# A change to a kernel

A Trainium2 kernel in Tile. Each change is traced through the code before it is run; then its result is given, and at the end why.

## The inputs

From the reference program:

~~~python
D_MODEL = 2048
BATCH = 1
SEQ = 256
DEPTH = 2
POOL_WINDOWS = (2, 4, 8, 16)
N_POOL_GROUPS = len(POOL_WINDOWS)
POOL_GROUP_DIM = D_MODEL // N_POOL_GROUPS
HEAD_DIM = 128
N_HEADS = D_MODEL // HEAD_DIM
DILATED_BRANCHES = ((128, 1), (512, 4), (2048, 16))
ATTN_BLOCK = 128
D_FF = 128 * ((8 * D_MODEL // 3 + 127) // 128)
CONV_WIDTH = 3
N_A_LAYERS = DEPTH // 2
N_B_LAYERS = DEPTH - N_A_LAYERS
DEEPNORM_ALPHA = (2.0 * DEPTH) ** 0.25
DEEPNORM_BETA = (8.0 * DEPTH) ** -0.25
LN_EPS = 1e-5
NEG_INF = -1e30
kernel_name = "yoco_pool_dilated_attn_convffn_deepnorm"
_drawn_inputs = setup_inputs
def setup_inputs(seed: int = 0) -> dict:
    key = jax.random.key(seed)
    ks = jax.random.split(key, 20)
    f32 = jnp.float32
    D, G, C, F = D_MODEL, N_POOL_GROUPS, POOL_GROUP_DIM, D_FF
    def nrm(k, shape, scale):
        return jax.random.normal(k, shape, f32) * scale
    return {
        "x": nrm(ks[0], (BATCH, SEQ, D), 1.0),
        "pool_w_in": nrm(ks[1], (N_A_LAYERS, D, D), D ** -0.5),
        "pool_w_grp": nrm(ks[2], (N_A_LAYERS, G, C, C), C ** -0.5),
        "pool_scale": 1.0 + nrm(ks[3], (N_A_LAYERS, D), 0.1),
        "pool_w_out": nrm(ks[4], (N_A_LAYERS, D, D), D ** -0.5 * DEEPNORM_BETA),
        "attn_w_q": nrm(ks[5], (N_B_LAYERS, D, D), D ** -0.5),
        "attn_w_o": nrm(ks[6], (N_B_LAYERS, D, D), D ** -0.5 * DEEPNORM_BETA),
        "shared_w_k": nrm(ks[7], (D, D), D ** -0.5),
        "shared_w_v": nrm(ks[8], (D, D), D ** -0.5 * DEEPNORM_BETA),
        "ffn_w_up": nrm(ks[9], (DEPTH, D, 2 * F), D ** -0.5 * DEEPNORM_BETA),
        "ffn_conv_w": nrm(ks[10], (DEPTH, CONV_WIDTH, 2 * F), CONV_WIDTH ** -0.5),
        "ffn_conv_b": nrm(ks[11], (DEPTH, 2 * F), 0.02),
        "ffn_w_down": nrm(ks[12], (DEPTH, F, D), F ** -0.5 * DEEPNORM_BETA),
        "ln1_g": 1.0 + nrm(ks[13], (DEPTH, D), 0.02),
        "ln1_b": nrm(ks[14], (DEPTH, D), 0.02),
        "ln2_g": 1.0 + nrm(ks[15], (DEPTH, D), 0.02),
        "ln2_b": nrm(ks[16], (DEPTH, D), 0.02),
    }
def setup_inputs(seed=0):
    import zlib
    import numpy as np
    out = dict(_drawn_inputs(seed))
    spreads = {}
    factors = {'ffn_conv_b': 8.0}
    for name, (base, spread) in spreads.items():
        noise = np.random.default_rng([zlib.crc32(name.encode()), seed]).standard_normal(out[name].shape)
        drawn = base * np.exp(spread * noise) if base else spread * noise
        out[name] = __import__('jax').numpy.asarray(drawn.astype(out[name].dtype))
    for name, factor in factors.items():
        out[name] = (out[name] * factor).astype(out[name].dtype)
    return out
~~~

## The kernel

This version passes the check below. Parts that the changes do not touch are left out, as marked.

~~~python
import math
from contextlib import ExitStack
import concourse.bass as bass
import concourse.tile as tile
from concourse import mybir
from concourse._compat import with_exitstack
from concourse.masks import make_identity
F32 = mybir.dt.float32
F32R = mybir.dt.float32r
I32 = mybir.dt.int32
AF = mybir.ActivationFunctionType
OP = mybir.AluOpType
AX = mybir.AxisListType
D = 2048
T = 256
P = 128
NQ = 4
FF = 5504
NF = FF // P
ALPHA = 4.0 ** 0.25
EPS = 1e-5
SP_AHEAD = 3
WARM = 5
WARM2 = 2
LD_AHEAD = 5
NEG = -1e30
@with_exitstack
def trunk(ctx: ExitStack, tc: tile.TileContext, x, pool_w_in, pool_w_grp, pool_scale, pool_w_out,
# ... lines 29 to 31 left out
    V, A, PE = nc.vector, nc.scalar, nc.tensor
    ctx.enter_context(tc.manual_schedule())
    const = ctx.enter_context(tc.tile_pool(name="const", bufs=1))
    rawp = ctx.enter_context(tc.tile_pool(name="rawp", bufs=3))
    wp = ctx.enter_context(tc.tile_pool(name="wp", bufs=SP_AHEAD + 1))
    xcp = ctx.enter_context(tc.tile_pool(name="xcp", bufs=7))
    hp = ctx.enter_context(tc.tile_pool(name="hp", bufs=5))
    lnp = ctx.enter_context(tc.tile_pool(name="lnp", bufs=1))
    psp = ctx.enter_context(tc.tile_pool(name="psp", bufs=8, space=bass.MemoryType.PSUM))
    def bank(nm):
        return psp.tile([P, 512], F32, name=nm, tag="ps")
    units = []
    state = {"loaded": 0, "split": 0, "done": 0}
    raw, wh, wl = {}, {}, {}
    pending, before = [], {}
    def pieces(i, nk):
        return [slice(k, k + 1) for k in range(nk)] if i < 4 else [slice(0, nk)]
    def do_load(i, part=None):
        src = units[i][0]
        if src is None:
            return
        nk, n = src.shape[0] // P, src.shape[1]
        if not part:
            raw[i] = rawp.tile([P, nk, n], F32, name=f"raw{i}", tag="raw")
        rows = src.rearrange("(k p) n -> p k n", p=P)
        ks = pieces(i, nk)
        for s in ks if part is None else ks[1:] if part else ks[:1]:
            nc.sync.dma_start(raw[i][:, s], rows[:, s])
    def do_split(i):
        if len(units[i]) > 3:
            return split_sums(i, units[i][3])
        r = raw.pop(i)
        shape = [P, r.shape[1], r.shape[2]]
        wh[i] = wp.tile(shape, F32R, name=f"wh{i}", tag="wh")
        wl[i] = wp.tile(shape, F32R, name=f"wl{i}", tag="wl")
        for j, s in enumerate(pieces(i, r.shape[1])):
            A.copy(wh[i][:, s], r[:, s])
            V.tensor_tensor(wl[i][:, s], r[:, s], wh[i][:, s].bitcast(F32), OP.subtract)
            if i == 0 and j == 0:
                x_quad(0, (1,))
    B1, B2, N1, N2 = slice(0, 2), slice(2, 4), slice(0, 256), slice(256, 512)
    def split_sums(i, kind):
        h = wh[i] = wp.tile([P, 4, 512], F32R, name=f"wh{i}", tag="wh")
        l = wl[i] = wp.tile([P, 4, 512], F32R, name=f"wl{i}", tag="wl")
# ... lines 76 to 92 left out
    def ahead(i):
        while state["loaded"] < min(len(units), i + LD_AHEAD + 1):
            do_load(state["loaded"])
            state["loaded"] += 1
        n = max(0, min(i - 1, SP_AHEAD) if i > 2 else 0)
        while state["split"] < min(len(units), i + n + 1):
            do_split(state["split"])
            state["split"] += 1
    def later(n, fn):
        if n == 0:
            fn()
        else:
            pending.append([n, fn])
    def run_units(upto):
        while state["done"] < upto:
# ... lines 108 to 118 left out
            for p in ready:
                p[1]()
            if post is not None:
                post()
            state["done"] += 1
    XW = T + 2
    def mm_quad(xq, ps, first, last, mode, mid, shifted):
        def go(h, l):
# ... lines 127 to 135 left out
            for i, (k, m) in enumerate(order):
                c = slice(m * P, (m + 1) * P)
                st, sp = first and k == 0, last and k == nk - 1
                if mode == "ab":
                    PE.matmul(ps[m], h[:, k, c], q[:, k, :, :T], start=st, stop=False)
                    PE.matmul(ps[m][:, :T], l[:, k, c], q[:, k, 0, :T], start=False, stop=sp and not shifted)
                else:
                    PE.matmul(ps[m][:, :n], h[:, k, c], q[:, k, 0, :n], start=st, stop=False)
                    PE.matmul(ps[m][:, :n], h[:, k, c], q[:, k, 1, :n], start=False, stop=False)
                    PE.matmul(ps[m][:, :n], l[:, k, c], q[:, k, 0, :n], start=False, stop=sp and not shifted)
                if sp and shifted:
                    PE.matmul(ps[m][:, :T], neg1, ST["cs"], start=False, stop=True)
                if mid is not None and i == 7:
                    mid()
        return go
    def group(w, r0s, c0, ncol, xqs, post, mode="ab", mids=(), shifted=False):
        ps = []
        for j, (r0, nr) in enumerate(r0s):
            last = j == len(r0s) - 1
            units.append((w[r0:r0 + nr, c0:c0 + ncol],
                          mm_quad(xqs[j], ps, j == 0, last, mode, mids[j] if j < len(mids) else None, shifted),
                          (lambda: post(ps)) if last else None))
    def group_tm(w, r0s, c0, ncol, xqs, post, apart=False, seven=(), early=None):
        ps, held = [], []
        def leave():
            early(*ps[2:4])
        def opened():
            ps.extend([bank("t0"), bank("t1")])
            if seven:
                ps.extend([bank("s2"), bank("s3")])
        opening, closing = (min(seven), max(seven)) if seven else (None, None)
        def mk_seven(kind, j):
            fst, fin, op, cl = j == 0, j == len(r0s) - 1, j == opening, j == closing
            def go(h, l):
                if kind == "a" and fst:
                    opened()
                x, sums = xqs[j](), seven[j]()
                def a(k, t):
                    return lambda hl, kk: x[:, k + kk, hl, t * P:t * P + P]
                def sm(i):
                    return lambda hl, kk: sums[i][hl][:, kk, :]
# ... lines 177 to 190 left out
        def go_t(h, l, q, t, j, to=None, c=slice(0, 512)):
            nk = h.shape[1]
            s = slice(t * P, t * P + P)
            to = ps[t] if to is None else to
            for k in range(nk):
                xh, xl = q[:, k, 0, s], q[:, k, 1, s]
                PE.matmul(to, xh, h[:, k, c], start=j == 0 and k == 0, stop=False)
                PE.matmul(to, xh, l[:, k, c], start=False, stop=False)
                PE.matmul(to, xl, h[:, k, c], start=False, stop=j == len(r0s) - 1 and k == nk - 1)
        def mk(j):
            def go(h, l):
# ... lines 202 to 205 left out
                held.append((h, l, xqs[j]()))
                if not apart:
                    for t in range(2):
                        go_t(*held[-1], t, j)
                    return
                go_t(*held[-1], 0, j)
                if j == len(r0s) - 1:
                    post(0, ps[0])
                    for half in range(2):
# ... lines 215 to 219 left out
        def done():
            if not apart:
                post(0, ps[0])
                if len(seven) < len(r0s):
                    post(1, ps[1])
                else:
                    post(1, ps[1], 0)
                for y, z in ST.pop("onto", ()):
                    nc.gpsimd.dma_start(y, z, accum_op=OP.add)
        for j, (r0, nr) in enumerate(r0s):
            src = w[r0:r0 + nr, c0:c0 + ncol]
            if j in seven:
                end = None if j < closing else leave if j < len(r0s) - 1 else lambda: (leave(), done())
                units.append((src, mk_seven("a", j), None, "a"))
                units.append((None, mk_seven("b", j), end, "b"))
                continue
            units.append((src, mk(j), done if j == len(r0s) - 1 else None))
    def quad_tile(nm):
        return xcp.tile([P, 4, 2, XW], F32R, name=nm, tag="xc")
    def lo_part(dst, src, n):
        V.tensor_tensor(dst[:, 0:n, 1, :T], src, dst[:, 0:n, 0, :T].bitcast(F32), OP.subtract)
    def split_act(dst, src):
        n = src.shape[1]
        A.copy(dst[:, 0:n, 0, :T], src)
        lo_part(dst, src, n)
    rows4 = [(512 * j, 512) for j in range(4)]
    pools = {}
    H, XC, XP, ST = {}, {}, {}, {}
    vec, cvec, gbx = [], [], {}
    ident = const.tile([P, P], F32, name="ident")
    onesd = const.tile([P, P], F32, name="onesd")
    neg1 = const.tile([P, P], F32R, name="neg1")
    ones4 = const.tile([P, P], F32R, name="ones4")
    epst = const.tile([P, 1], F32, name="epst")
    inv = const.tile([P, 1, 16], F32, name="inv")
    cnt = const.tile([P, 3, P], F32, name="cnt")
    negm = const.tile([P, 3, P], F32, name="negm")
    xsrcs = [lambda j=j: XC[j] for j in range(4)]
    psrcs = [lambda j=j: XP[j] for j in range(4)]
    def resid_last(c, first, lay, which, after):
        def post(ps):
            for m in range(4):
# ... lines 262 to 270 left out
            if c == 0:
                s = fold(H[0], None, "S0", F32R)
                later(1, lambda: shift(s, first, lay, which))
            elif c < 3:
                n = 3 if c == 1 and not first else 1
                later(n, lambda: stats(c))
                later(n + 1, lambda: xp(c, lay, which))
            else:
                folds(3)
                xp(3, lay, which)
                later(1, lambda: chain(ps[0], lay, which, after))
        return post
    def square(q, m):
        if m == 0:
            ST["sq"] = lnp.tile([P, 4, T], F32, name="sq", tag="sq")
        A.activation(ST["sq"][:, m:m + 2], H[q][:, m:m + 2], AF.Square)
    def fold(src, acc, nm, dt=F32):
        t2 = lnp.tile([P, 2, T], F32, name="fold2", tag="fold2")
        V.tensor_tensor(t2, src[:, 0:2, :], src[:, 2:4, :], OP.add)
        t1 = lnp.tile([P, T], dt, name=nm, tag=nm if acc is None and dt == F32 else "f1")
        V.tensor_tensor(t1, t2[:, 0, :], t2[:, 1, :], OP.add)
        if acc is None:
            return t1
        V.tensor_tensor(acc, acc, t1, OP.add)
        return acc
    def folds(q):
        ST["S"] = fold(H[q], ST["S"], "S")
        ST["Q"] = fold(ST["sq"], ST["Q"], "Q")
    def stats(q):
        square(q, 0)
        square(q, 2)
        folds(q)
    def shift(s, first, lay, which):
        ps = bank("shift")
        PE.matmul(ps[:, :T], ones4, s, start=True, stop=True)
        cs = lnp.tile([P, T], F32R, name="cs", tag="cs")
# ... lines 307 to 310 left out
        def one():
            V.tensor_tensor(H[0], H[0], cb, OP.subtract)
            if first:
                pre(1)
            stats(0)
        def two():
            xp(0, lay, which)
            if first:
                pre(2)
                pre(3)
        def pre(q):
            V.scalar_tensor_tensor(H[q], H[q], ALPHA, cb, op0=OP.mult, op1=OP.subtract)
        later(1, one)
        later(2, two)
    def xp(q, lay, which):
        g0 = 32 * which
        XP[q] = t = quad_tile("xp")
        for m in range(4):
            g = vec[lay][:, g0 + 4 * q + m:g0 + 4 * q + m + 1]
            A.activation(t[:, m, 0, :T], H[q][:, m, :], AF.Copy, scale=g)
            V.scalar_tensor_tensor(t[:, m, 1, :T], H[q][:, m, :], g, t[:, m, 0, :T].bitcast(F32),
                                   op0=OP.mult, op1=OP.subtract)
        A.copy(t[:, :, :, T:], gbx[lay, which][:, 4 * q:4 * q + 4].bitcast(F32))
    def chain(ps, lay, which, after):
        PE.matmul(ps[:, :T], onesd, ST["S"], start=True, stop=True)
        PE.matmul(ps[:, T:], onesd, ST["Q"], start=True, stop=True)
        rm = lnp.tile([P, 4, T], F32, name="rm", tag="sq")
# ... lines 338 to 341 left out
        A.activation(var, var, AF.Sqrt, bias=epst)
# ... lines 343 to 346 left out
        def norm(q):
            V.tensor_tensor(H[q], H[q], rb, OP.mult)
            V.tensor_tensor(H[q], H[q], mb, OP.subtract)
        def affine(q):
            XC[q] = quad_tile("xc")
            for m in range(4):
                j = 4 * q + m
                A.activation(H[q][:, m, :], H[q][:, m, :], AF.Identity,
                             scale=vec[lay][:, g0 + j:g0 + j + 1], bias=vec[lay][:, g0 + 16 + j:g0 + 17 + j])
            A.copy(XC[q][:, :, 0, :T], H[q])
        def lo(q):
            lo_part(XC[q], H[q], 4)
            if after is not None:
                later((8, 11, 14, 17)[q], lambda: after(q))
        norm(0)
        for q in range(4):
            if q > 0:
                later(1 + q, lambda q=q: lo(q - 1))
            later(1 + q, lambda q=q: affine(q))
            if q < 3:
                later(1 + q, lambda q=q: norm(q + 1))
        later(5, lambda: lo(3))
    def norm_evac(ps, nb, dst):
        wgb = lnp.tile([P, 4, 2], F32, name="wgb", tag="wgb", bufs=2)
        for m in range(nb):
            A.copy(wgb[:, m, :], ps[m][:, T:XW])
        for m0 in range(0, nb, 2):
            ts = [(m, dst(m)) for m in range(m0, min(nb, m0 + 2))]
            for m, t in ts:
                V.tensor_tensor(t, ps[m][:, :T], ST["rs"], OP.mult)
            for m, t in ts:
                V.scalar_tensor_tensor(t, ST["mr"], wgb[:, m, 0:1], t, op0=OP.mult, op1=OP.subtract)
                A.activation(t, t, AF.Identity, scale=-1.0, bias=wgb[:, m, 1:2])
    def turns(mark, n, nb):
        a, b = units[mark:mark + n], units[mark + n:mark + n + nb]
        units[mark:mark + n + nb] = a[:n - 1] + b[:1] + a[n - 1:] + b[1:]
    def add_last(w, rows, srcs, first, lay, which, after=None):
        for c in range(4):
            group(w, rows, 512 * c, 512, srcs, resid_last(c, first, lay, which, after),
                  mode="a" if c == 3 else "ab", shifted=c > 0 and not first)
    PADW = 16
    pooled_q, mixed_q = {}, {}
    def pool_post(g):
        def post(ps):
            pp = pools["pool"]
            w = 2 << g
            p = pools["pb"][g % 2]
            for m in range(4):
                A.copy(p[:, m, PADW:], ps[m][:, :T])
                if g < 3:
                    V.tensor_tensor(p[:, m, PADW:], p[:, m, PADW:], ps[m][:, T:], OP.add)
            cur, lo, sh = p, 0, 1
            while sh < w:
                nxt = pp.tile([P, 4, PADW + T], F32, name="sw", tag="sw", bufs=2)
                V.tensor_tensor(nxt[:, :, lo + sh:], cur[:, :, lo + sh:], cur[:, :, lo:PADW + T - sh], OP.add)
                cur, lo, sh = nxt, lo + sh, 2 * sh
            po = pp.tile([P, 4, PADW + T], F32, name="po", tag="sw", bufs=2)[:, :, :T]
            n = w - 1
            e = pp.tile([P, 4, 16], F32, name="edge", tag="edge", bufs=2)
            V.tensor_tensor(e[:, :, :n], cur[:, :, PADW:PADW + n], inv[:, :, :n].to_broadcast([P, 4, n]), OP.mult)
            V.tensor_tensor(po[:, :, :n], e[:, :, :n], p[:, :, PADW:PADW + n], OP.subtract)
            V.scalar_tensor_tensor(po[:, :, n:], cur[:, :, PADW + n:], 1.0 / w, p[:, :, PADW + n:],
                                   op0=OP.mult, op1=OP.subtract)
            def two():
                pooled_q[g] = quad_tile("pooled")
                split_act(pooled_q[g], po)
            later(1, two)
        return post
    def grp_post(g):
        def post(ps):
            mixed_q[g] = t = quad_tile("mixed")
            for m in range(4):
                sc = vec[0][:, 64 + 4 * g + m:65 + 4 * g + m]
                A.activation(t[:, m, 0, :T], ps[m][:, :T], AF.Copy, scale=sc)
                V.scalar_tensor_tensor(t[:, m, 1, :T], ps[m][:, :T], sc, t[:, m, 0, :T].bitcast(F32),
                                       op0=OP.mult, op1=OP.subtract)
        return post
    XIN = {}
    def x_quad(q, halves=(0, 1)):
        xin = XIN
        if halves[0] == 0:
            H[q] = hp.tile([P, 4, T], F32, name="h", tag="h")
            XC[q] = quad_tile("xc")
        for half in halves:
            ps = bank("xT")
            for kk in range(2):
                for t in range(2):
                    k = 2 * half + kk
                    PE.transpose(ps[:, kk * T + t * P:kk * T + t * P + P], xin[q, t][:, k * P:(k + 1) * P], ident)
            pv2 = ps.rearrange("p (k t) -> p k t", k=2)
            s = slice(2 * half, 2 * half + 2)
            A.copy(XC[q][:, s, 0, :T], pv2)
            V.tensor_tensor(XC[q][:, s, 1, :T], pv2, XC[q][:, s, 0, :T].bitcast(F32), OP.subtract)
            before.setdefault(min(q + 1, 3), []).append(lambda s=s, pv2=pv2: A.copy(H[q][:, s, :], pv2))
    def add_in(g, mids=()):
        group(pool_w_in[0], rows4, 512 * g, 512, xsrcs, pool_post(g), mode="a" if g == 3 else "ab", mids=mids)
    def add_grp(g):
        group(pool_w_grp[0, g], [(0, 512)], 0, 512, [lambda: pooled_q[g]], grp_post(g), mode="a")
    marks = []
    add_in(3, mids=[lambda q=q: x_quad(q) for q in (1, 2, 3)])
    add_in(2)
    add_grp(3)
    add_in(1)
    add_grp(2)
    add_in(0)
    add_grp(1)
    mark = len(units)
    add_last(pool_w_out[0], [(512 * j, 512) for j in (3, 2, 1, 0)], [lambda j=j: mixed_q[j] for j in (3, 2, 1, 0)],
             True, 0, 0, after=lambda q: to_tokens(q))
    outs = units[mark:]
    del units[mark:]
    units.extend(outs[:2])
    add_grp(0)
    units.extend([outs[2], outs[4], outs[3]] + outs[5:])
    marks.append(len(units))
    def ffn(lay):
        w_up, w_dn = ffn_w_up[lay], ffn_w_down[lay]
        gq, gates, xs = {}, {}, {}
        chunks = [(0, 3), (3, 6), (6, 8), (8, 11)]
        every = (0, 1, 2, 3)
        sevens = {q: every for q in range(8)}
        sevens[0] = sevens[3] = (2, 3)
        sets = {0: "C", 1: "A", 2: "B", 3: "C", 4: "A", 5: "B", 6: "A", 7: "B", 9: "A"}
        if lay == 1:
            sevens[9] = (0, 2)
        else:
            del sevens[7]
        free, done, own_at = {}, {}, {}
        def pads():
            u = pools["ffn"].tile([P, 4, 2 + T], F32, name="u", tag="t4")
            V.memset(u[:, :, 0:2], 0.0)
            return u
        def evac(ps, nb, mode):
            u = pads()
            if mode == "x":
                norm_evac(ps, nb, lambda m: u[:, m, 2:])
                return u
            for m in range(nb):
                A.copy(u[:, m, 2:], ps[m][:, T:])
                V.tensor_tensor(u[:, m, 2:], u[:, m, 2:], ps[m][:, :T], OP.add)
            return u
        def conv(u, blk0, nb, then, quick=False):
            cv = cvec[lay]
            c = pools["ffn"].tile([P, 4, T], F32, name="c", tag="t4")
            for m in range(nb):
                j = blk0 + m
                A.activation(c[:, m, :], u[:, m, 2:], AF.Identity, scale=cv[:, 2, j:j + 1], bias=cv[:, 3, j:j + 1])
            def tap(i, to):
                for m in range(nb):
                    j = blk0 + m
                    A.activation(to[:, m, :], u[:, m, i:i + T], AF.Copy, scale=cv[:, i, j:j + 1])
                V.tensor_tensor(c[:, :nb], c[:, :nb], to[:, :nb], OP.add)
            def second():
                tap(1, pools["ffn"].tile([P, 4, T], F32, name="a", tag="t4"))
            def third():
                tap(0, u[:, :, 0:T])
                then(c)
            for n, fn in ((1, second), (2, third)):
                later(0 if quick else n, fn)
        def gate_post(q, nb, mode):
            def post(ps):
                later(2 if mode == "x" else 0, lambda: gate_chain(q, nb, mode, ps))
            return post
        def gate_chain(q, nb, mode, ps):
                u = evac(ps, nb, mode)
                def gated(c):
                    def three():
                        A.activation(c[:, :nb], c[:, :nb], AF.Silu)
                        gates[q] = c
                    later(1, three)
                later(1, lambda: conv(u, 4 * q, nb, gated))
        def left_sums(q, s):
            where = sets[q]
            fp = pools["ffn"]
            pool, tag = {"A": (lnp, "sq"), "B": (hp, "h"), "C": (fp, "xsc")}[where]
            two = pool.tile([P, 2, 2, 2, P], F32R, name="xs01", tag=tag, bufs=1 if where == "C" else None)
            def apart():
                return [lnp.tile([P, 2, P], F32R, name=f"xs3{nm}", tag=nm) for nm in ("S", "Q")]
            if where == "B":
                one = apart()
            else:
                one = fp.tile([P, 2, 2, P], F32R, name="xs2", tag="xs" if where == "A" else "xsd", bufs=1)
                one = [one[:, 0], one[:, 1]]
            if q == 9:
                own = apart()
            else:
                own = [gq[q][:, 0:2, hl, P:T] for hl in range(2)]
            xs[q] = [[two[:, i, hl] for hl in range(2)] for i in range(2)] + [one, own]
            a11, a12, a21, a22 = (s[:, k:k + 2, t * P:t * P + P] for k, t in ((0, 0), (2, 0), (0, 1), (2, 1)))
            f = pools["ffn"].tile([P, 4, 2 + T], F32, name="f", tag="t4")[:, :, :T]
            d = [f[:, i].rearrange("p (k t) -> p k t", k=2) for i in range(4)]
            V.tensor_tensor(d[0], a21, a22, OP.add)
            V.tensor_tensor(d[1], d[0], a11, OP.subtract)
            V.tensor_tensor(d[2], a21, a11, OP.subtract)
            if q not in own_at:
                V.tensor_tensor(d[3], a12, d[1], OP.subtract)
            def rest():
                both = f[:, 0:2].rearrange("p s (k t) -> p s k t", k=2)
                halve([((two[:, :, 0], two[:, :, 1]), both), (one, d[2])] + [(own, d[3])] * (q not in own_at))
            def halve(vs):
                for v, src in vs:
                    A.copy(v[0], src)
                for v, src in vs:
                    V.tensor_tensor(v[1], src, v[0].bitcast(F32), OP.subtract)
            def last():
                f = pools["ffn"].tile([P, 4, 2 + T], F32, name="f", tag="t4")[:, :, :T]
                d = [f[:, i].rearrange("p (k t) -> p k t", k=2) for i in range(2)]
                for hl in range(2):
                    V.tensor_tensor(d[hl], gq[q][:, 2:4, hl, :P].bitcast(F32), two[:, 1, hl].bitcast(F32), OP.subtract)
                V.tensor_tensor(d[0], d[0], d[1], OP.add)
                halve([(own, d[0])])
            later(1, rest)
            if q in own_at:
                at(own_at[q], last)
        def val_post(q, nb, mode):
            def post(ps):
                later(1 if q == 0 else 0, lambda: val_chain(q, nb, mode, ps))
            return post
        def val_chain(q, nb, mode, ps):
            u = evac(ps, nb, mode)
            def valued(c):
                s = gates.pop(q)
                V.tensor_tensor(s[:, :nb], s[:, :nb], c[:, :nb], OP.mult)
                def three():
                    gq[q] = quad_tile("g")
                    split_act(gq[q], s[:, :nb])
                    if q in sevens:
                        left_sums(q, s)
                at(free.get(q, 0), three)
            after(done.get(q, 0) or state["done"] + (0 if q in (2, 5) or (q == 10 and lay == 0) else 1), lambda: conv(u, NF + 4 * q, nb, valued, q == 10))
        def after(u, fn):
            later(max(u - state["done"], 0), fn)
        def at(u, fn):
            later(max(u - state["done"], 1), fn)
        def up(q):
            nb = min(4, NF - 4 * q)
            x0 = q == 0
            mode = "x" if x0 else "ab"
            mark = len(units)
            group(w_up, rows4, 512 * q, nb * P, psrcs if x0 else xsrcs, gate_post(q, nb, mode),
                  mode=mode)
            group(w_up, rows4, FF + 512 * q, nb * P, xsrcs, val_post(q, nb, "ab"))
            us = units[mark:]
            del units[mark:]
            return us[:4], us[4:]
        def weave(us, ks):
            items = []
            for k in ks:
                if len(k) > 3 and k[3] == "b":
                    items[-1].append(k)
                else:
                    items.append([k])
            ends = []
            def put(item):
                units.extend(item)
                ends.append(len(units) - 1)
            for i, u in enumerate(us):
                if len(items) == 2 and i % 2 == 0:
                    put(items[i // 2])
                units.append(u)
                if len(items) > 2 and i > 0:
                    put(items[i - 1])
            return ends
        def down(n, last):
            qs = (7, 6) if n == 2 and lay == 0 else range(*chunks[n])
            rows = [(512 * q, min(512, FF - 512 * q)) for q in qs]
            srcs = [lambda q=q: gq[q] for q in qs]
            groups = []
            mark = len(units)
            for c in range(4):
                sv = {j: (lambda q=q: xs[q]) for j, q in enumerate(qs) if c in sevens.get(q, ())}
                group_tm(w_dn, rows, 512 * c, 512, srcs, tm_post(lay, n, c), apart=last and c == 3,
                         seven=sv, early=early_post(c, not last))
                groups.append(units[mark:])
                del units[mark:]
            return groups
        for q in range(3):
            for us in up(q):
                units.extend(us)
        for n in (0, 1):
            d = down(n, False)
            q = chunks[n + 1][0]
            ends = [weave(us, ks) for us, ks in zip(up(q) + up(q + 1), d)]
            free[q] = done[q + 1] = ends[3][-1]
            own_at[chunks[n][0]] = ends[1][0]
            if n == 0:
                for us in up(q + 2):
                    units.extend(us)
        d = down(2, False)
        for us, ks in zip(up(8) + up(9) + up(10), [()] + d + [()]):
            units.extend(us)
            units.extend(ks)
        free[9] = len(units) - 5
        mark = len(units)
        if lay == 0:
            rows = [(512 * q, min(512, FF - 512 * q)) for q in (8, 9, 10)]
            add_last(w_dn, rows, [lambda q=q: gq[q] for q in (8, 9, 10)], False, 0, 1)
            turns(mark, 3, 3)
        else:
            groups = down(3, True)
            for g in groups:
                units.extend(g)
            turns(mark, len(groups[0]), len(groups[1]))
    HT = {}
    def to_tokens(q):
        if q == 0:
            ST["hb"] = hp.tile([P, 4, T], F32, name="hb", tag="h")
        hb = ST["hb"]
        hf = hb.rearrange("p m t -> p (m t)")
        V.transpose(hf.rearrange("p (t m c) -> p m t c", t=2, m=4), H[q].rearrange("p m (t c) -> p m t c", t=2))
        def to():
            HT[q] = hp.tile([P, 4, T], F32, name="ht", tag="h").rearrange("p a t -> p (a t)").rearrange(
                "p (t c) -> p t c", t=2)
            return HT[q].rearrange("p t c -> p (t c)")
        moves(hf, to)
    def moves(fr, to):
        fr = fr.rearrange("p (k b j) -> p b k j", k=8, b=4)
        dst = []
        def part(i, n):
            if i == 0:
                dst.append(to().rearrange("p (k a j) -> p a k j", k=8, a=4))
            for ab in range(i, i + n):
                a, b = ab // 4, ab % 4
                nc.sync.dma_start(dst[0][32 * b:32 * b + 32, a], fr[32 * a:32 * a + 32, b])
        for k, (i, n) in enumerate(((0, 6), (6, 5), (11, 5))):
            later(k + 1, lambda i=i, n=n: part(i, n))
    def to_features(c):
        hb = hp.tile([P, 4, T], F32, name="hb", tag="h")
        hf = hb.rearrange("p m t -> p (m t)")
        V.transpose(hf.rearrange("p (m t c) -> p t m c", m=4, t=2), HT[c].rearrange("p t (m c) -> p t m c", m=4))
        def to():
            H[c] = hp.tile([P, 4, T], F32, name="h", tag="h")
            return H[c].rearrange("p m t -> p (m t)")
        moves(hf, to)
    def early_post(c, by_dma):
        def post(p16, p75):
            w = lnp.tile([P, 512], F32, name="w", tag="fold2")
            u = lnp.tile([P, 256], F32, name="u3", tag="f1")
# ... lines 685 to 689 left out
            if by_dma:
                u5 = lnp.tile([P, 256], F32, name="u5", tag="cs")
# ... lines 692 to 701 left out
    def tm_post(lay, n, c):
        parts = [slice(0, 256), slice(256, 512)]
        first, last = n == 0, n == 3
        def post(t, ps, half=None):
            y = HT[c][:, t, :]
            if lay == 0 and n == 2 and t == 1:
                later(3, lambda: to_features(c))
            if half is None and first:
# ... lines 710 to 715 left out
            else:
                V.tensor_tensor(y[:, parts[half]], y[:, parts[half]], ps[:, :256], OP.add)
            if not last:
                return
            if c == 0 and t == 0:
                ST["bn"] = lnp.tile([P, 2, 8, 6], F32, name="bn", tag="cs")
            for i in range(2) if half is None else (half,):
                V.bn_stats(ST["bn"][:, t, 2 * c + i, :], y[:, parts[i]])
            if c == 2 and t == 1:
                for nm, w in (("g", ln2_g), ("b", ln2_b)):
                    r = rawp.tile([P, 4, 512], F32, name=nm, tag="raw")
# ... lines 727 to 733 left out
        def store(by, cc, t, c=slice(0, 512)):
            by.dma_start(out[0, t * P:(t + 1) * P, 512 * cc:512 * cc + 512][:, c], HT[cc][:, t, c])
        def early():
            for t in range(2):
                for cc in range(3):
                    z = HT[cc][:, t, :]
                    V.tensor_tensor(z, z, ST["g"][:, cc, :], OP.mult)
        def finish0():
            mv = lnp.tile([P, 6], F32, name="mv", tag="mv", bufs=2)
# ... lines 743 to 749 left out
            w = lnp.tile([P, 2, 512], F32, name="w", tag="sq")
# ... lines 751 to 756 left out
            t = lnp.tile([P, 512], F32, name="w2", tag="fold2")
            V.scalar_tensor_tensor(t, g[2], mv[:, 4:5], b[2], op0=OP.mult, op1=OP.add)
            V.scalar_tensor_tensor(z[2], z[2], mv[:, 3:4], t, op0=OP.mult, op1=OP.add)
            for cc in (2, 0, 1):
                store(nc.sync, cc, 0)
        def finish1():
            mv = lnp.tile([P, 6], F32, name="mv", tag="mv", bufs=2)
            V.bn_aggr(mv[:, 0:2], ST["bn"][:, 1])
            z = [HT[cc][:, 1, :] for cc in range(4)]
            g, b = [ST["g"][:, cc, :] for cc in range(4)], [ST["b"][:, cc, :] for cc in range(4)]
            ps = [bank("gb") for cc in range(3)]
            for cc in range(3):
                PE.matmul(ps[cc], ident, b[cc], start=True, stop=False)
            A.activation(mv[:, 2:3], mv[:, 1:2], AF.Sqrt, bias=epst)
            V.reciprocal(mv[:, 3:4], mv[:, 2:3])
            V.scalar_tensor_tensor(mv[:, 4:5], mv[:, 0:1], -1.0, mv[:, 3:4], op0=OP.mult, op1=OP.mult)
            dg = lnp.tile([P, P], F32, name="dg", tag="f1")
            V.tensor_scalar(dg, ident, mv[:, 4:5], None, op0=OP.mult)
            for cc in range(3):
                PE.matmul(ps[cc], dg, g[cc], start=False, stop=True)
            V.scalar_tensor_tensor(z[3], z[3], mv[:, 0:1], g[3], op0=OP.subtract, op1=OP.mult)
            V.scalar_tensor_tensor(z[3], z[3], mv[:, 3:4], b[3], op0=OP.mult, op1=OP.add)
            store(nc.scalar, 3, 1)
            for cc in range(2):
                V.scalar_tensor_tensor(z[cc], z[cc], mv[:, 3:4], ps[cc], op0=OP.mult, op1=OP.add)
                store((nc.sync, nc.scalar)[cc], cc, 1)
            for by, c in zip((nc.sync, nc.scalar), parts):
                V.scalar_tensor_tensor(z[2][:, c], z[2][:, c], mv[:, 3:4], ps[2][:, c], op0=OP.mult, op1=OP.add)
                store(by, 2, 1, c)
        return post
    ffn(0)
    marks.append(len(units))
    scale = 1.0 / math.sqrt(P)
    qk, pr, oq, pT, vts = {}, {}, {}, {}, {}
    def v_tile(c):
        if c not in vts:
            vts[c] = pools["attn"].tile([P, 2, 512], F32, name="vt", tag="vt")
        return vts[c][:, 0, :], vts[c][:, 1, :]
    def v_post(c):
        def post(t, ps):
            v = v_tile(c)[t]
            if c > 0:
                V.tensor_tensor(v, v, ps, OP.add)
            elif t == 0:
                A.copy(v, ps)
            else:
                V.tensor_copy(v, ps)
            if t == 1 and c == 3:
                later(1, lambda: transposes(c, (0, 1)))
                later(2, lambda: transposes(c, (2, 3)))
                later(2, lambda: outputs(c, (0, 1)))
                later(3, lambda: outputs(c, (2, 3)))
        return post
    def v_early(c):
        def early(p16, p75):
            v0, v1 = v_tile(c)
            left, right = v0[:, :256], v0[:, 256:]
            A.copy(left, p16[:, :256])
            V.tensor_tensor(right, left, p16[:, 256:], OP.add)
            V.tensor_tensor(v1[:, :256], right, p75[:, :256], OP.add)
            V.tensor_tensor(right, right, p75[:, 256:], OP.add)
            V.tensor_tensor(v1[:, 256:], v1[:, :256], p75[:, 256:], OP.add)
        return early
    vsums = {}
    def v_sums(q, then):
        ap = pools["attn"]
        x = H[q]
        a11, a12, a21, a22 = (x[:, k:k + 2, t * P:t * P + P] for k, t in ((0, 0), (2, 0), (0, 1), (2, 1)))
        f = ap.tile([P, 4, T], F32, name="f", tag="k")
        d = [f[:, i].rearrange("p (k t) -> p k t", k=2) for i in range(4)]
        V.tensor_tensor(d[0], a21, a22, OP.add)
        V.tensor_tensor(d[1], d[0], a11, OP.subtract)
        V.tensor_tensor(d[2], a21, a11, OP.subtract)
        V.tensor_tensor(d[3], a12, d[1], OP.subtract)
        def rest():
            if q < 3:
                t = quad_tile("xsum")
                vsums[q] = [[t[:, i, hl, :T].rearrange("p (k t) -> p k t", k=2) for hl in range(2)] for i in range(4)]
                split_act(t, f)
                then()
                return
            w = lnp.tile([P, 2, T], F32R, name="vs0", tag="fold2")
            z = ap.tile([P, 2, T], F32R, name="vs3", tag="vs3")
            vs = [[w[:, 0], w[:, 1]], [z[:, 0], z[:, 1]]]
            for pair in (("S", "Q"), ("cs", "f1")):
                vs.append([lnp.tile([P, T], F32R, name=f"vs{nm}", tag=nm) for nm in pair])
            for i, v in enumerate(vs):
                A.copy(v[0], f[:, i])
            for i, v in enumerate(vs):
                V.tensor_tensor(v[1], f[:, i], v[0].bitcast(F32), OP.subtract)
            vsums[q] = [[u.rearrange("p (k t) -> p k t", k=2) for u in v] for v in vs]
            then()
        later(1, rest)
    def qk_post(nm, hq):
        def post(ps):
            later(2 if hq == 0 and nm == "k" else 0, lambda: evac(ps))
        def evac(ps):
            ap = pools["attn"]
            o = ap.tile([P, 4, T], F32, name=nm, tag=nm)
            qk[nm] = o
            if hq == 0 and nm == "k":
                norm_evac(ps, 4, lambda m: o[:, m, :])
            else:
                for m in range(4):
                    A.copy(o[:, m, :], ps[m][:, T:])
                    V.tensor_tensor(o[:, m, :], o[:, m, :], ps[m][:, :T], OP.add)
            if nm == "q":
                later(2, lambda: scores(hq, range(0, 2)))
                later(3, lambda: scores(hq, range(2, 4)))
                if hq < 3:
                    later(4, lambda: blocks(hq, (0, 1)))
                    later(7, lambda: blocks(hq, (2, 3)))
                    later(8, lambda: outputs(hq, (0, 1)))
                    later(11, lambda: outputs(hq, (2, 3)))
                if hq == 0:
                    later(4, lambda: v_sums(3, lambda: v_sums(1, lambda: v_sums(2, lambda: None))))
        return post
    def scores(hq, ms):
        ap = pools["attn"]
        for m in ms:
            ps = bank("s")
            q, k = qk["q"][:, m, :], qk["k"][:, m, :]
            PE.matmul(ps[:, 0:P], q[:, :P], k[:, :P], start=True, stop=True)
            PE.matmul(ps[:, P:3 * P], q[:, P:], k, start=True, stop=True)
            if m % 2 == 0:
                two = ap.tile([P, 2, 3, P], F32, name="p", tag="p", bufs=2)
            s = two[:, m % 2]
            sf, nf, cf = (t.rearrange("p a b -> p (a b)") for t in (s, negm, cnt))
            V.scalar_tensor_tensor(sf, ps[:, :3 * P], scale, nf, op0=OP.mult, op1=OP.add)
            mx = ap.tile([P, 6], F32, name="mx", tag="mx", bufs=4)
            parts = ((0, slice(0, P)), (1, slice(P, 3 * P)))
            for t, sl in parts:
                V.tensor_reduce(mx[:, t:t + 1], sf[:, sl], AX.X, OP.max)
            V.tensor_scalar(mx[:, 2:4], mx[:, 0:2], -1.0, None, op0=OP.mult)
            for t, sl in parts:
                A.activation(sf[:, sl], sf[:, sl], AF.Exp, bias=mx[:, 2 + t:3 + t])
            pr[hq, m] = (s, mx, two)
        for m in ms:
            s, mx, _ = pr[hq, m]
            sf, cf = (t.rearrange("p a b -> p (a b)") for t in (s, cnt))
            for t, sl in parts:
                V.scalar_tensor_tensor(sf[:, sl], sf[:, sl], 1.0, cf[:, sl], op0=OP.mult, op1=OP.mult,
                                       accum_out=mx[:, 4 + t:5 + t])
            V.reciprocal(mx[:, 0:2], mx[:, 4:6])
            for t, sl in parts:
                V.tensor_scalar(sf[:, sl], sf[:, sl], mx[:, t:t + 1], None, op0=OP.mult)
    def turned(hq, ms):
        pool, tag = (pools["attn"], "pT") if ms[0] == 0 else (lnp, "sq")
        t = pool.tile([P, 2, 3 * P], F32, name="pTs", tag=tag)
        for m in ms:
            pT[hq, m] = t[:, m % 2]
        return t
    def transposes(hq, ms):
        t = turned(hq, ms)
        for m in ms:
            ps = bank("pT")
            s = pr.pop((hq, m))[0]
            for i in range(3):
                PE.transpose(ps[:, i * P:(i + 1) * P], s[:, i, :], ident)
            A.copy(t[:, m % 2], ps[:, :3 * P])
    def blocks(hq, ms):
        two = pr.pop((hq, ms[0]))[2]
        pr.pop((hq, ms[1]))
        b = hp.tile([P, 6 * P], F32, name="pb", tag="h")
        V.transpose(b, two.rearrange("p h s k -> p (h s k)"))
        t = turned(hq, ms)
        to = t.rearrange("p h s -> p (h s)").rearrange("p (k a j) -> p a k j", k=6, a=4)
        fr = b.rearrange("p (k b j) -> p b k j", k=6, b=4)
        def move(rows):
            for i in rows:
                for j in range(4):
                    nc.sync.dma_start(to[32 * j:32 * j + 32, i], fr[32 * i:32 * i + 32, j])
        later(1, lambda: move((0, 1)))
        later(2, lambda: move((2, 3)))
    def outputs(hq, ms):
        if ms[0] == 0:
            oq[hq] = quad_tile("o")
        vt = vts[hq]
        for m in ms:
            hd = slice(m * P, (m + 1) * P)
            ps = bank("o")
            t = pT.pop((hq, m))
            PE.matmul(ps[:, :T], vt[:, 0, hd], t[:, :T], start=True, stop=False)
            PE.matmul(ps[:, P:T], vt[:, 1, hd], t[:, T:], start=False, stop=True)
            A.copy(oq[hq][:, m, 0, :T], ps[:, :T])
            V.tensor_tensor(oq[hq][:, m, 1, :T], ps[:, :T], oq[hq][:, m, 0, :T].bitcast(F32), OP.subtract)
    def v_group(hq):
        js = (0, 1, 2, 3)
        seven = {0: (), 1: (1, 2, 3), 2: (1, 2, 3), 3: (3,)}[hq]
        group_tm(shared_w_v, rows4, 512 * hq, 512, xsrcs, v_post(hq),
                 seven={j: (lambda j=j: vsums[j]) for j in js if j in seven}, early=v_early(hq))
    for hq in range(4):
        x0 = hq == 0
        group(shared_w_k, rows4, 512 * hq, 512, psrcs if x0 else xsrcs, qk_post("k", hq), mode="x" if x0 else "ab")
        if hq in (1, 2):
            v_group(hq)
        group(attn_w_q[0], rows4, 512 * hq, 512, xsrcs, qk_post("q", hq))
        if hq in (0, 3):
            v_group(hq)
    add_last(attn_w_o[0], rows4, [lambda j=j: oq[j] for j in range(4)], True, 1, 0, after=to_tokens)
    marks.append(len(units))
    ffn(1)
    marks.append(len(units))
    with tc.tile_pool(name="start", bufs=1) as stp:
        one1 = stp.tile([P, P], F32, name="one1")
        for q in range(NQ):
            for t in range(2):
                XIN[q, t] = stp.tile([P, 512], F32, name=f"xin{q}{t}")
            halves = [slice(0, 256), slice(256, 512)] if q == 0 else [slice(0, 512)]
            for i, h in enumerate(halves):
                for t in range(2):
                    nc.sync.dma_start(XIN[q, t][:, h], x[0, t * P:(t + 1) * P, 512 * q:512 * q + 512][:, h])
                if q == 0:
                    do_load(0, i)
            if q in (1, 2):
                do_load(q)
            if q < 3:
                state["loaded"] = q + 1
            if q == 0:
# ... lines 976 to 983 left out
        A.activation(ones4, one1, AF.Copy, scale=4.0 / D)
# ... lines 985 to 992 left out
    with tc.tile_pool(name="pool", bufs=1) as pp:
        pools["pool"] = pp
        pools["pb"] = [pp.tile([P, 4, PADW + T], F32, name=f"pb{i}") for i in range(2)]
# ... lines 996 to 998 left out
        for l in range(2):
            n = 80 if l == 0 else 64
            r = pp.tile([80, P], F32, name=f"vrow{l}")
# ... lines 1002 to 1006 left out
            cr = pp.tile([2 * NF, 4, P], F32, name=f"crow{l}")
# ... lines 1008 to 1010 left out
        def late_consts(l):
# ... lines 1012 to 1014 left out
            t = const.tile([P, 80], F32, name=f"vec{l}")
            A.copy(t[:, :n], ps[:, :n])
            vec.append(t)
            for which in ((0, 1) if l == 0 else (0,)):
                gx = const.tile([P, 16, 2, 2], F32R, name=f"gb{l}{which}")
# ... lines 1020 to 1026 left out
            t = const.tile([P, 4, 2 * NF], F32, name=f"cv{l}")
            A.copy(t, ps.rearrange("p (j c) -> p j c", j=4)[:, :, :2 * NF])
            cvec.append(t)
        def masks(i):
            both = lnp.tile([P, 4, T], F32, name="dist", tag="sq")
            dist, fm = (both[:, j, :P] for j in range(2))
            two = lnp.tile([P, 2, T], I32, name="idist", tag="fold2")
# ... lines 1034 to 1053 left out
    with tc.tile_pool(name="ffn0", bufs=4) as fp:
        pools["ffn"] = fp
        run_units(marks[1])
    with tc.tile_pool(name="attn", bufs=1) as ap:
        pools["attn"] = ap
        run_units(marks[2])
    with tc.tile_pool(name="ffn1", bufs=4) as fp:
        pools["ffn"] = fp
        run_units(marks[3])
_INS = ["x", "pool_w_in", "pool_w_grp", "pool_scale", "pool_w_out", "attn_w_q", "attn_w_o", "shared_w_k",
        "shared_w_v", "ffn_w_up", "ffn_conv_w", "ffn_conv_b", "ffn_w_down", "ln1_g", "ln1_b", "ln2_g", "ln2_b"]
_OUTS = [((1, 256, 2048), "float32")]
def kernel(**inputs):
# ... lines 1067 to 1073 left out
    for name in _INS:
        a = _np.ascontiguousarray(inputs[name])
        arrays[f"in_{name}_dram"] = a
        args.append(nc.dram_tensor(f"in_{name}_dram", a.shape, _mybir.dt.from_np(a.dtype), kind="ExternalInput").ap())
    for i, (shape, dtype) in enumerate(_OUTS):
        dt = _mybir.dt.from_np(_np.dtype(dtype))
        args.append(nc.dram_tensor(f"out_{i}_dram", shape, dt, kind="ExternalOutput").ap())
    with _tile.TileContext(nc) as tc:
        trunk(tc, *args)
    r = _run(nc, [arrays], core_ids=[0])
    got = tuple(r.results[0][f"out_{i}_dram"] for i in range(len(_OUTS)))
    return got[0]
~~~

## The check

Each version is built for the chip and then run in the instruction-level simulator with its race detector on. The run must end, and the outputs must be finite and agree with the reference within bounds. A version can fail by a data race, a semaphore race, a deadlock, NaN or inf, wrong values, a read of memory that it has not written, or a refusal by the build. The simulator fills memory that was never written with NaN and refuses most reads of bytes that still belong to an earlier tile. Tile gives a tile its slot at its first write; tiles of one tag take their slots in the order in which the code first writes them, while other ready work may be reordered; a deadlock over slots is found when the kernel is built. The race detector takes semaphore waits and drains, with what follows from them, as order. Queue order serves between TensorE's matmuls and transposes, except in the row-tile case below; on another engine it does not order a compute instruction's write after an earlier compute instruction's read, whatever the distance. It also counts as data races, when nothing orders them, two engines on one PSUM bank and 32-partition quadrant, reads included; two matmuls from different row tiles of one tiling mode into one bank and quadrant; and two Pool instructions in which different Q7 cores both read or both write the same 16 partitions, the cores being counted from each operand's start partition. A wait on an engine's compute instruction covers its earlier compute instructions. Most reads of SBUF or PSUM bytes last written under another tensor's name are refused, padding included.

## Change 1, to the kernel above

~~~diff
--- before.py
+++ after.py
@@ -466,11 +466,11 @@
         every = (0, 1, 2, 3)
         sevens = {q: every for q in range(8)}
         sevens[0] = sevens[3] = (2, 3)
-        sets = {0: "C", 1: "A", 2: "B", 3: "C", 4: "A", 5: "B", 6: "A", 7: "B", 9: "A"}
+        sets = {0: "C", 1: "A", 2: "B", 3: "C", 4: "A", 5: "B", 6: "A", 7: "CB"[lay], 9: "A"}
         if lay == 1:
             sevens[9] = (0, 2)
         else:
-            del sevens[7]
+            sevens[7] = (0, 1)
         free, done, own_at = {}, {}, {}
         def pads():
             u = pools["ffn"].tile([P, 4, 2 + T], F32, name="u", tag="t4")
@@ -527,7 +527,7 @@
             else:
                 one = fp.tile([P, 2, 2, P], F32R, name="xs2", tag="xs" if where == "A" else "xsd", bufs=1)
                 one = [one[:, 0], one[:, 1]]
-            if q == 9:
+            if len(sevens[q]) < 4 and q not in own_at:
                 own = apart()
             else:
                 own = [gq[q][:, 0:2, hl, P:T] for hl in range(2)]
@@ -866,8 +866,8 @@
                 if hq < 3:
                     later(4, lambda: blocks(hq, (0, 1)))
                     later(7, lambda: blocks(hq, (2, 3)))
-                    later(8, lambda: outputs(hq, (0, 1)))
-                    later(11, lambda: outputs(hq, (2, 3)))
+                    later(12 if hq == 1 else 8, lambda: outputs(hq, (0, 1)))
+                    later(14 if hq == 1 else 11, lambda: outputs(hq, (2, 3)))
                 if hq == 0:
                     later(4, lambda: v_sums(3, lambda: v_sums(1, lambda: v_sums(2, lambda: None))))
         return post
~~~

### Trace

1. The diff, hunk by hunk.
 - `sets[7]` becomes "C" in layer 0 (tags "xsc", "xsd") and stays "B" in layer 1. Layer 0 gains `sevens[7] = (0, 1)`, which adds "a"/"b" units.
 - `own` comes from `apart()` (lnp tags "S", "Q") when `len(sevens[q]) < 4 and q not in own_at`.
 - `outputs(1, ...)` moves from 8 and 11 units after the q group to 12 and 14. It reads `vts[1]` (tag "vt") and `pT`, takes PSUM banks "o", and writes `oq[1]` (tag "xc").

2. Which q takes `apart()`? `own_at` is filled while `ffn` builds its units, before any `left_sums` runs, so it holds 0 and 3. Layer 0 then gives only q = 7, and layer 1 only q = 9, as before. `d[3]` is computed because 7 is not in `own_at`, and `(own, d[3])` is written by `halve`. The shapes [P, 2, 128] agree.

3. Are the slots for q = 7 free in layer 0? `done[7] = ends[3][-1] = E` is the last unit of down(1). The conv starts at E, its taps at E+1 and E+2, `three` at E+3 and `rest` at E+4. "xsc" and "xsd" last belonged to q = 3, and "S" and "Q" to q = 5. Both are consumed by down(1), which ended at E. up(8) takes E+1 to E+8, so the first unit of `d[0]` is E+9 and finds `xs[7]` ready. The tags already exist, "xsc" and "xsd" in `ffn0` and "S" and "Q" in lnp, so no space is added.

4. Does the extra unit in `d[0]` and `d[1]` upset anything? With qs = (7, 6), c = 0 and 1 have `seven` = {0, 1} and call `post(1, ps[1], 0)`. c = 2 and 3 keep {1}. Layer 1 already uses full sets for two rows. `free[9] = len(units) - 5` still names the last unit of `d[3]`. The "t4" tile `f` lives from E+3 to E+4, before gate 8's chain allocates at that unit's post. The bodies of `mk_seven`, `early_post` and `split_sums` are partly left out; nothing printed objects.

5. Attention units. The order around hq = 1 and 2 is: k1, v1, q1, k2, v2, q2. Let Q be the last unit of q1, where `qk_post("q", 1)` registers the calls.
 - k2 has four units, Q+1 to Q+4.
 - v2 has `seven` = (1, 2, 3), so 1 + 2·3 = 7 units, Q+5 to Q+11.
 - q2 has Q+12 to Q+15.

6. When is `vts[2]` first written? For v2, closing = 3 = len(r0s) − 1, so the end of Q+11 runs `(leave(), done())`. `leave` calls `v_early(2)`, whose `v_tile(2)` makes a new tile with tag "vt" and whose `A.copy(left, p16[:, :256])` is its first write. The pool is `tc.tile_pool(name="attn", bufs=1)`, and the tile gives no other bufs: one slot.

7. When is `vts[1]` last read? In `run_units`, `for p in ready: p[1]()` comes before `post()`. With the old count of 11, `outputs(1, (2, 3))` ran in Q+11 ahead of that unit's post, just before the slot passed on. The countdown lines are left out, but 14 lies beyond Q+11 on any unit count. Now the calls come at Q+12 and Q+14, after `vts[2]` is first written. `vt = vts[hq]` still names the old tile, and both PE matmuls read `vt[:, 0, hd]` and `vt[:, 1, hd]`.

8. Does the program have a way out? The ACT copy into `vts[2]` needs the slot, and the slot is released only after every access of `vts[1]`, including the matmuls at Q+14. Those need banks "o". v2 holds four of the eight banks, since their evacuation begins with the blocked copy. q2's four accumulating banks are open from Q+12 to Q+15. That makes eight, so the Q+14 matmuls have no bank until v2's are evacuated. Any "o" bank taken earlier also waits on `A.copy(oq[hq]...)`, queued on ACT behind the blocked copy in the order that `tc.manual_schedule()` keeps. The wait closes on itself.

9. Other resources of the move: "pT" is next taken by the first `move` of `blocks(2, (0, 1))` at Q+20 and "sq" by that of `blocks(2, (2, 3))` at Q+23, both after Q+14. `oq[1]` is only allocated later. These close; "vt" alone fails.

10. Weighing: the layer-0 sums look sound. The delayed outputs put reads of `vts[1]` after the first write of `vts[2]` in a one-slot tag. The reads keep the old handle, so this shows not as stale values but as a release that cannot come. The forecast is a slot deadlock, found when the kernel is built.

Verdict before the run: it deadlocks (chance of passing: 4 in 100).

### Result

The version deadlocked.

~~~text
DeadlockException: Deadlock detected!
Tile o_10929 (needed by I-10930, InstMatmult from kernel.py::939) is waiting for a slot of tag 'ps' of pool 'psp' (bufs=8); all of that tag's slots are held by acc_10892, acc_10893, acc_10894, acc_10895, s2_10648, s3_10649, t0_10646, t1_10647.
Tile vt_10878 (needed by I-10879, InstTensorCopy from kernel.py::814) is waiting for a slot of tag 'vt' (without tag= or offset=, a tile's tag is its name) of pool 'attn' (bufs=1); all of that tag's slots are held by vt_10229.
Tile raw238_10939 (needed by I-10940, InstDMACopy from kernel.py::59) is waiting for a slot of tag 'raw' of pool 'rawp' (bufs=3); all of that tag's slots are held by raw235_10824, raw236_10848, raw237_10886.
If the tiles on a line above must be live at the same time, raise bufs= for their tag or give some of them another tag.
  line 1081, in kernel: with _tile.TileContext(nc) as tc:
~~~

## Trying a fix

Steps 6 to 8 found it: `vt_10878` waits for the one slot of `vt_10229`, while `o_10929` finds all 8 `ps` slots held by `acc_10892` to `acc_10895` and v2's `t0`, `t1`, `s2`, `s3`. Counts 12 and 14 both miss the bound, Q+11; neither may exceed 11.

~~~diff
--- before.py
+++ after.py
@@ -867,6 +867,6 @@
                     later(4, lambda: blocks(hq, (0, 1)))
                     later(7, lambda: blocks(hq, (2, 3)))
-                    later(12 if hq == 1 else 8, lambda: outputs(hq, (0, 1)))
-                    later(14 if hq == 1 else 11, lambda: outputs(hq, (2, 3)))
+                    later(10 if hq == 1 else 8, lambda: outputs(hq, (0, 1)))
+                    later(11, lambda: outputs(hq, (2, 3)))
                 if hq == 0:
                     later(4, lambda: v_sums(3, lambda: v_sums(1, lambda: v_sums(2, lambda: None))))
~~~

Both calls now read `vts[1]` before the post of Q+11 first writes `vts[2]`, so the single "vt" slot can pass on, and the first call keeps a delay of two units. At Q+10 v2 holds four banks and four are left for "o". No other "xc" tile is first written between Q+8 and Q+10. The remaining risk is a fault in the new layer-0 sums that the deadlock hid, such as one in the left-out seven-product code; that seems small. Chance of passing: 88 in 100.

The patched version passed the check.

The pass confirms that counts 10 and 11 leave no cycle over slots and that the layer-0 sums run with them; the sums were not tested alone, and the version was not run on a chip. The patch cures the fault. It takes back the whole delay of the second call and half that of the first. By the printed counts `vts[1]` is written 15 units after q0 and `vts[3]` 13 after q2, so the other heads need no mending.

## Why change 1 failed

The rule, which is how Tile releases a tile: a tag's slot passes on only when every access of its holder is done. With `bufs=1` on "attn", the last read of `vts[hq]` must be able to run while the first write of the next "vt" tile waits, or come before it in the code. Here it could not: each read needs a `ps` bank, and all eight were held by v2 and q2, whose evacuations are or follow the blocked ACT copy. Before the change counts 8 and 11 kept to it: the second call came in the very unit of that write, and `for p in ready` runs ahead of `post()`.

On a chip. The build stops while the instructions are being ordered, so no program exists and nothing reaches a chip.

The trace in hindsight. The forecast was right. Steps 6 to 8 decided it. Step 8 places the block late with "so the Q+14 matmuls have no bank". The message's stuck tile is `o_10929`. The ids 10929 to 10938 fit two heads at five ids each, ahead of `raw238_10939`, so the first "o" bank, at Q+12, likely already fails. Step 9's ""vt" alone fails" leaves out tag "ps", which the message lists as full. The layer-0 sums of steps 2 to 4 stand unchanged in the patched version, so its pass settles their doubts for this check. Step 4 leaned on partly left-out bodies. `run_units` is partly left out too, but the message agrees with the counts.

To carry over. When a deferred read is moved later, count units to the next first write of that tag's slot, and check that the moved reader can still get its own PSUM bank while the blocked writer's banks are held.
